# A change to a kernel

A Trainium2 kernel in Tile. Each change is traced through the code before it is run; then its result is given, and at the end why.

## The inputs

From the reference program:

~~~python
D_MODEL = 1024
BATCH = 1
SEQ = 4096
DEPTH = 1
DEC_BATCH = 8
DEC_SEQ = 16
PAST_LEN = 1024
CHUNK = 64
MIX_WIDTH = D_MODEL
POOL_WINDOWS = (2, 4, 8, 16)
POOL_GROUP_DIM = D_MODEL // 16
POOL_WIDTH = len(POOL_WINDOWS) * POOL_GROUP_DIM
POOL_HIST = max(POOL_WINDOWS) - 1
CONV_WIDTH = 3 * D_MODEL // 8
CONV_K = 3
CONV_HIST = CONV_K - 1
GMLP_WIDTH = 3 * D_MODEL // 8
GMLP_HEADS = 6
GMLP_HEAD_DIM = GMLP_WIDTH // GMLP_HEADS
GMLP_CHUNK = 128
SPLIT_SIZES = (POOL_WIDTH, POOL_WIDTH,
               CONV_WIDTH, CONV_WIDTH, CONV_WIDTH, CONV_WIDTH,
               GMLP_WIDTH, GMLP_WIDTH, GMLP_WIDTH)
PROJ_WIDTH = sum(SPLIT_SIZES)
EPS = 1e-6
kernel_name = "hybrid_pool_conv_gmlp_stream_step"
_drawn_inputs = setup_inputs
def setup_inputs(seed: int = 0) -> dict:
    key = jax.random.key(seed)
    ks = jax.random.split(key, 20)
    nrm = lambda k, s, sc: jax.random.normal(k, s, jnp.float32) * sc
    D = D_MODEL
    return {
        "x_prompt": nrm(ks[0], (BATCH, SEQ, D), 1.0),
        "x_sample": nrm(ks[1], (DEC_BATCH, DEC_SEQ, D), 1.0),
        "state_pool": nrm(ks[2], (DEPTH, DEC_BATCH, POOL_HIST, POOL_WIDTH), 1.0),
        "state_conv": nrm(ks[3], (DEPTH, DEC_BATCH, CONV_HIST, CONV_WIDTH), 1.0),
        "c_prompt": nrm(ks[4], (BATCH, D), 1.0),
        "c_sample": nrm(ks[5], (DEC_BATCH, D), 1.0),
        "norm_g": 1.0 + nrm(ks[6], (DEPTH, D), 0.05),
        "w_ada": nrm(ks[7], (DEPTH, D, 3 * D), 0.5 * D ** -0.5),
        "b_ada": nrm(ks[8], (DEPTH, 3 * D), 0.02),
        "w_in": nrm(ks[9], (DEPTH, D, PROJ_WIDTH), D ** -0.5),
        "w_pool": nrm(ks[10], (DEPTH, len(POOL_WINDOWS), POOL_GROUP_DIM, POOL_GROUP_DIM), POOL_GROUP_DIM ** -0.5),
        "pool_scale": 1.0 + nrm(ks[11], (DEPTH, POOL_WIDTH), 0.1),
        "w_conv": nrm(ks[12], (DEPTH, CONV_K, CONV_WIDTH), CONV_K ** -0.5),
        "v_norm_g": 1.0 + nrm(ks[13], (DEPTH, GMLP_WIDTH), 0.05),
        "v_norm_b": nrm(ks[14], (DEPTH, GMLP_WIDTH), 0.02),
        "w_s": nrm(ks[15], (DEPTH, GMLP_HEADS, GMLP_CHUNK, GMLP_CHUNK), GMLP_CHUNK ** -0.5),
        "b_s": 1.0 + nrm(ks[16], (DEPTH, GMLP_HEADS, GMLP_CHUNK), 0.1),
        "w_out": nrm(ks[17], (DEPTH, MIX_WIDTH, D), MIX_WIDTH ** -0.5),
        "final_norm_g": 1.0 + nrm(ks[18], (D,), 0.05),
    }
def setup_inputs(seed=0):
    import zlib
    import numpy as np
    out = dict(_drawn_inputs(seed))
    spreads = {}
    factors = {'state_pool': 3.742, 'pool_scale': 6.36, 'v_norm_b': 2.963, 'b_s': 4.077}
    for name, (base, spread) in spreads.items():
        noise = np.random.default_rng([zlib.crc32(name.encode()), seed]).standard_normal(out[name].shape)
        drawn = base * np.exp(spread * noise) if base else spread * noise
        out[name] = __import__('jax').numpy.asarray(drawn.astype(out[name].dtype))
    for name, factor in factors.items():
        out[name] = (out[name] * factor).astype(out[name].dtype)
    return out
~~~

## The kernel

This version passes the check below.

~~~python
from contextlib import ExitStack
import numpy as np
import concourse.bass as bass
import concourse.tile as tile
from concourse import mybir
from concourse._compat import with_exitstack
from concourse.masks import make_identity
F32 = mybir.dt.float32
F16 = mybir.dt.float16
BF16 = mybir.dt.bfloat16
I32 = mybir.dt.int32
AF = mybir.ActivationFunctionType
ALU = mybir.AluOpType
AX = mybir.AxisListType
P = 128
D = 1024
KT = D // P
SEQ = 4096
NB = 8
ND = 16
TB = 2
BT = TB * P
NPB = SEQ // BT
EPS = 1e-6
WINDOWS = (2, 4, 8, 16)
HIST = 15
MAGIC = 0x5F3759DF
PARTS = ((0, 0), (0, 1), (1, 0))
COLS = dict(p=0, zp=256, gb=512, gc=896, hx=1280, zc=1664, u=2048, v=2432, zg=2816)
class Blk:
    def __init__(self, i):
        self.i = i
        self.dec = i == NPB
        self.n = P if self.dec else BT
        self.tt = self.n // P
        self.last = i == NPB - 1
@with_exitstack
def trunk_kernel(ctx, tc, x, xs, xT, xsT, cT, wada, bada, badag, ng, win, winpT, wout, wpool, pscale, wconv,
                 lng, lnb, lngr, lnbr, wsT, wsS, bsr, bsS, fg, stp, stc, csel, cexp, ccnt, cinv,
                 y, ys, npp, ncp, nps, ncs, nvs):
    nc = tc.nc
    gsd = nc.dram_tensor("gate_s", (P, D), F32, kind="Internal").ap()
    pool = lambda name, bufs, **kw: ctx.enter_context(tc.tile_pool(name=name, bufs=bufs, **kw))
    wts = pool("wts", 1)
    con = pool("con", 1)
    hlp = pool("hlp", 2)
    yfp = pool("yfp", 1)
    xp = pool("xp", 4)
    tp = pool("tp", 2)
    sm = pool("sm", 3)
    psp = pool("psp", 8, space=bass.MemoryType.PSUM)
    def psum(name):
        return psp.tile([P, 512], F32, tag="ps", name=name)
    def pow2(m, inv, s):
        u = sm.tile([P, 4], I32, tag="p2u", name="p2u")[:, :m.shape[1]]
        nc.vector.tensor_scalar(u, m.bitcast(I32), 1, 0x3F800000, ALU.logical_shift_right, ALU.bitwise_and)
        nc.vector.tensor_scalar(s.bitcast(I32), u, -1, 204 * 2 ** 23, ALU.mult, ALU.add)
        nc.vector.tensor_scalar(inv.bitcast(I32), u, 50 * 2 ** 23, None, ALU.add)
    def rsqrt(v, n):
        def new(name):
            return temp(name, n) if n > 8 else sm.tile([P, n], F32, tag=name, name=name)
        t = new("rs_t").bitcast(I32)
        nc.vector.tensor_scalar(t, v.bitcast(I32), 1, None, ALU.logical_shift_right)
        r = new("rs_r")
        nc.vector.tensor_scalar(r.bitcast(I32), t, -1, MAGIC, ALU.mult, ALU.add)
        y = new("rs_y")
        nc.vector.tensor_scalar(y, v, -0.5, None, ALU.mult)
        for _ in range(3):
            q = new("rs_q")
            nc.vector.tensor_tensor(q, r, r, ALU.mult)
            nc.vector.tensor_tensor(q, q, y, ALU.mult)
            r2 = new("rs_r")
            nc.vector.scalar_tensor_tensor(r2, q, 1.5, r, ALU.add, ALU.mult)
            r = r2
        return r
    def allsum(m, n=1):
        mb = sm.tile([P, 4], BF16, tag="asum", name="asum")[:, :n]
        with nc.allow_low_precision(reason="half the exponent of the sum is all that is used"):
            nc.vector.tensor_reduce(mb, m.rearrange("p (n w) -> p n w", n=n), AX.X, ALU.add)
        ps = psum("ps_sum")[:, :n]
        nc.tensor.matmul(ps, ones, mb, start=True, stop=True)
        return ps
    def split(dst_hi, dst_lo, src, s, pool=False, alone=False):
        if alone:
            nc.scalar.activation(src, src, AF.Identity, scale=s)
            nc.scalar.copy(dst_hi, src)
            nc.gpsimd.tensor_tensor(dst_lo, src, dst_hi, ALU.subtract)
            return
        if pool:
            nc.gpsimd.tensor_scalar(dst_hi, src, s, 1.0, ALU.mult, ALU.mult)
        else:
            nc.scalar.activation(dst_hi, src, AF.Identity, scale=s)
        nc.vector.scalar_tensor_tensor(dst_lo, src, s, dst_hi, ALU.mult, ALU.subtract)
    def bound(out, src):
        junk = wide("junk").bitcast(BF16)[:, :src.shape[1] * src.shape[2]].rearrange("p (a b) -> p a b", a=src.shape[1])
        nc.scalar.activation(junk, src, AF.Square, accum_out=out)
    def absmax(out, src, axis=AX.X):
        nc.vector.tensor_reduce(out, src, axis, ALU.max, apply_absolute_value=True)
    def temp(name, n, dtype=F32):
        return tp.tile([P, BT], dtype, tag="tt", name=name, bufs=9)[:, :n]
    def wide(name):
        return tp.tile([P, 2 * BT], F32, tag="xk", name=name, bufs=3)
    def seg(ap, f=ND):
        return ap.rearrange("p (s f) -> p s f", f=f)
    ones = con.tile([P, P], BF16, name="ones")
    nc.vector.memset(ones, 1.0)
    ident = con.tile([P, P], F32, name="ident")
    make_identity(nc, ident)
    def load(ap, shape, name, queue=None):
        t = con.tile(shape, F32, name=name)
        (queue or nc.sync).dma_start(t, ap)
        return t
    c_sb = load(cT, [P, KT, 32], "c_sb", nc.scalar)
    sel = load(csel, [P, NB + 1], "sel", nc.scalar)
    ba = load(bada, [P, 24], "ba", nc.scalar)
    g_in = load(ng, [P, KT], "g_in", nc.scalar)
    def xrows(k, t):
        return xs if k.dec else x[(k.i * TB + t) * P:(k.i * TB + t + 1) * P, :]
    def load_stats(k):
        ss = sm.tile([P, k.tt], F32, tag="ss", name="ss")
        for t in range(k.tt):
            xt = xp.tile([P, D], F32, tag="x", name="xt")
            nc.sync.dma_start(xt, xrows(k, t))
            nc.scalar.activation(xt, xt, AF.Square, accum_out=ss[:, t:t + 1])
        v = sm.tile([P, k.tt], F32, tag="msq", name="msq")
        nc.vector.tensor_scalar(v, ss, 1.0 / D, EPS, ALU.mult, ALU.add)
        return rsqrt(v, k.tt)
    blocks = [Blk(i) for i in range(NPB + 1)]
    order = [(g, j) for j in range(2) for g in ("gc", "hx", "gb", "zc")] + [("v", 0)]
    order += [(g, 2) for g in ("gc", "hx", "gb", "zc")] + [(g, j) for g in ("p", "zp") for j in range(2)]
    order += [(g, j) for j in range(3) for g in ("u", "zg")]
    width = lambda f: 3 if f[0] == "v" else 1
    slot = {f: sum(map(width, order[:i])) for i, f in enumerate(order)}
    NW, AHEAD = 25, 8
    LA, SC = 5, 6
    HP = 1
    RA, FO = 2, 6
    ALT = 20
    wall = wts.tile([P, NW + 8, 2 * KT * P], F16, name="wall")
    def parts(at, n):
        return wall[:, at:at + n, :].rearrange("p n c -> p (n c)").rearrange("p (a k c) -> p a k c", a=2, k=KT)
    def raw(at, n=1):
        return wall[:, at:at + n, :].rearrange("p n c -> p (n c)").bitcast(F32).rearrange("p (k c) -> p k c", k=KT)
    def w_load(f):
        for i in range(width(f)):
            src = winpT[f[1]] if f[0] == "p" else win[COLS[f[0]] // P + f[1] + i]
            nc.sync.dma_start(raw(slot[f] + i + AHEAD), src)
    state = {"at": 0}
    nc.scalar.activation(c_sb, c_sb, AF.Silu)
    nc.vector.tensor_scalar(ba[:, 8:16], ba[:, 8:16], 1.0, None, ALU.add)
    def ada_load(ch):
        st = raw(NW + 4 * (ch % 2) if ch > 1 else 4 * ch, 4)
        cuts = (0, 4, 6, 8) if ch == 1 else (0, 4, 8)
        for a, z in zip(cuts, cuts[1:]):
            nc.sync.dma_start(st[:, a:z, :], wada[ch, :, a:z, :])
        return st
    def ada_chunk(st):
        ps = psum("ps_ada")
        for k in range(KT):
            j = 32 * (k % 4)
            nc.tensor.matmul(ps[j:j + 32, :], c_sb[:, k, :], st[:, k, :], start=k < 4, stop=k >= 4,
                             tile_position=(0, j))
        t = wide("t_ada")
        nc.scalar.copy(t, ps)
        return t
    Am = con.tile([P, KT, NB + 1], F32, name="Am")
    Bm = con.tile([P, KT, NB + 1], F32, name="Bm")
    ih = con.tile([P, 1], F32, name="ih")
    sh = con.tile([P, 1], F32, name="sh")
    def hprep(b, r):
        n = b.n
        ps = psum("ps_r")
        for t in range(b.tt):
            nc.tensor.transpose(ps[:, t * P:(t + 1) * P], r[:, t:t + 1].broadcast_to([P, P]), ident)
        h = hlp.tile([P, 2, KT, BT], F16, tag="hl", name="h")
        for k2 in range(KT // 2):
            xk = wide("xk")[:, :2 * n].rearrange("p (a b) -> p a b", a=2)
            nc.sync.dma_start(xk, xsT[:, 2 * k2:2 * k2 + 2, :] if b.dec else xT[b.i, :, 2 * k2:2 * k2 + 2, :])
            for e in range(2):
                k = 2 * k2 + e
                t = temp("ht", n)
                hi, lo = h[:, 0, k, :n], h[:, 1, k, :n]
                if not b.dec:
                    A, B = Am[:, k, NB:NB + 1], Bm[:, k, NB:NB + 1]
                    nc.vector.scalar_tensor_tensor(t, xk[:, e, :], A, ps[:, :n], ALU.mult, ALU.mult)
                    nc.scalar.activation(hi, t, AF.Identity, bias=B)
                    nc.vector.scalar_tensor_tensor(lo, t, B, hi, ALU.add, ALU.subtract)
                else:
                    sh3 = [P, NB, ND]
                    A = Am[:, k, 0:NB].unsqueeze(2).broadcast_to(sh3)
                    B = Bm[:, k, 0:NB].unsqueeze(2).broadcast_to(sh3)
                    nc.vector.tensor_tensor(seg(t), seg(xk[:, e, :]), A, ALU.mult)
                    nc.vector.tensor_tensor(t, t, ps[:, :n], ALU.mult)
                    nc.vector.tensor_tensor(seg(t), seg(t), B, ALU.add)
                    nc.scalar.copy(hi, t)
                    nc.vector.tensor_tensor(lo, t, hi, ALU.subtract)
        if b.dec:
            nc.gpsimd.tensor_copy(h[:, :, :, n:n + ND], state["tail"])
        return h
    def normalise0(x0):
        one = wide("one")[:, :P]
        nc.vector.memset(one, 1.0)
        ps = psum("ps_r")[:, :BT]
        for q in range(2):
            sq = xp.tile([P, 4, BT], F32, tag="x", name="sq")
            nc.scalar.activation(sq, x0[:, 4 * q:4 * q + 4, :], AF.Square)
            for k in range(4):
                nc.tensor.matmul(ps, one, sq[:, k, :], start=q == 0 and k == 0, stop=q == 1 and k == 3)
        v = temp("msq", BT)
        nc.vector.tensor_scalar(v, ps, 1.0 / D, EPS, ALU.mult, ALU.add)
        r = rsqrt(v, BT)
        nc.vector.tensor_tensor(x0, x0, r.unsqueeze(1).broadcast_to([P, KT, BT]), ALU.mult)
    def hprep0(x0):
        h = hlp.tile([P, 2, KT, BT], F16, tag="hl", name="h")
        with tc.high_priority():
            for k in range(KT):
                t, hi = temp("ht", BT), h[:, 0, k, :]
                A, B = Am[:, k, NB:NB + 1], Bm[:, k, NB:NB + 1]
                nc.scalar.activation(hi, x0[:, k, :], AF.Identity, scale=A, bias=B)
                nc.vector.tensor_scalar(t, x0[:, k, :], A, B, ALU.mult, ALU.add)
                (nc.gpsimd if k % 2 else nc.vector).tensor_tensor(h[:, 1, k, :], t, hi, ALU.subtract)
        return h
    w_hl, w_inv = {}, {}
    at_v = order.index(("v", 0))
    groups = [order[0:1], order[1:2]] + [order[i:i + 2] for i in range(2, at_v, 2)] + [order[at_v:at_v + 1]]
    groups += [order[i:i + 2] for i in range(at_v + 1, len(order), 2)]
    def fold(i, st):
        pss = []
        for hf in range(2):
            ps = psum("ps_fold").rearrange("p (k c) -> p k c", k=4)
            for k in range(4):
                nc.tensor.matmul(ps[:, k, :], st[:, 4 * hf + k, :], state["G"]["wpool"][:, i, :], start=True, stop=True)
            pss.append(ps)
        for hf in range(2):
            nc.scalar.copy(st[:, 4 * hf:4 * hf + 4, :], pss[hf])
    def unfold():
        m = sm.tile([P, 4], F32, tag="wm", name="wm")
        sts = []
        for i in range(2):
            st = xp.tile([P, KT, P], F32, tag="x", name="st_p")
            nc.sync.dma_start(st, win[COLS["p"] // P + i])
            bound(m[:, i:i + 1], st)
            sts.append(st)
        inv = con.tile([P, 2], F32, name="pinv")
        s = sm.tile([P, 2], F32, tag="ps", name="ps", bufs=1)
        pow2(allsum(m[:, 0:2], 2), inv, s)
        nc.vector.tensor_scalar(inv, inv, ih, None, ALU.mult)
        for i in range(2):
            w = parts(slot[("p", i)], 1)
            split(w[:, 0], w[:, 1], sts[i], s[:, i:i + 1])
            w_inv[("p", i)] = inv[:, i:i + 1]
    squares = con.tile([P, NW], F32, name="wsq")
    w_s = con.tile([P, len(order)], F32, name="w_s")
    w_i = con.tile([P, len(order)], F32, name="w_i")
    done = {"bound": 0, "scale": 0, "split": 0}
    def bound_next():
        i = done["bound"]
        f = order[i]
        for e in range(slot[f], slot[f] + width(f)):
            bound(squares[:, e:e + 1], raw(e + AHEAD))
        done["bound"] += 1
    def scale_next():
        i, n = done["scale"], len(groups[0])
        fs = groups.pop(0)
        a = slot[fs[0]]
        inv, s = w_i[:, i:i + n], w_s[:, i:i + n]
        pow2(allsum(squares[:, a:a + n * width(fs[0])], n), inv, s)
        nc.vector.tensor_scalar(inv, inv, ih, None, ALU.mult)
        done["scale"] += n
    def split_next():
        i = done["split"]
        f = order[i]
        w = parts(slot[f], width(f))
        for e in range(width(f)):
            cols = slice(e * P, (e + 1) * P)
            split(w[:, 0, :, cols], w[:, 1, :, cols], raw(slot[f] + e + AHEAD), w_s[:, i:i + 1],
                  pool=(slot[f] + e) % 4 < 3, alone=slot[f] >= ALT and slot[f] % 2 == 0)
        w_hl[f], w_inv[f] = w, w_i[:, i:i + 1]
        done["split"] += 1
    def prep_to(bounds, splits):
        while done["scale"] < min(splits, len(order)):
            scale_next()
        while done["split"] < min(splits, len(order)):
            split_next()
        while done["bound"] < min(bounds, len(order)):
            bound_next()
    def prep_after(b, f):
        if b.i:
            return
        i = order.index(f) + 1
        if i == FO:
            for e in range(2):
                fold(e, raw(slot[("p", e)] + AHEAD))
        splits = i + min(LA, RA + i)
        bounds = max(splits, splits + SC)
        at_p = order.index(("p", 0))
        if i < FO:
            bounds = min(bounds, at_p)
        if i <= FO:
            splits = min(splits, at_p)
        prep_to(bounds, splits)
    def small_weights():
        g = {}
        g["wpool"] = load(wpool, [P, 2, P], "wpool_sb")
        g["pscale"] = load(pscale, [P, 2], "pscale_sb")
        g["wconv"] = load(wconv, [P, 3, 3], "wconv_sb")
        g["stc"] = load(stc, [P, 3, NB, 2], "stc_sb")
        g["cinv"] = load(cinv, [P, 2], "cinv_sb")
        g["ccnt"] = load(ccnt, [P, 2, ND], "ccnt_sb")
        lg = load(lng, [P, 6], "lng_sb")
        lb = load(lnb, [P, 6], "lnb_sb")
        g["qh"] = con.tile([P, 3, 2], F32, name="qh")
        g["ph"] = con.tile([P, 2, HIST], F32, name="ph")
        nc.vector.memset(g["qh"], 0.0)
        nc.vector.memset(g["ph"], 0.0)
        g["lg"], g["lb"] = lg, lb
        return g
    def mixer(g, dec):
        st = xp.tile([P, 6, P], F32, tag="x", name="st_ws")
        nc.sync.dma_start(st, wsS if dec else wsT)
        if not dec:
            nc.vector.memset(st[64:128, :, 0:64], 0.0)
        m = sm.tile([P, 1], F32, tag="wsm", name="wsm", bufs=1)
        bound(m, st)
        inv = sm.tile([P, 1], F32, tag="wsi", name="wsi", bufs=1)
        s = sm.tile([P, 1], F32, tag="wss", name="wss", bufs=1)
        pow2(allsum(m), inv, s)
        w = con.tile([P, 2, 6, P], F16, tag="ws", name="ws")
        split(w[:, 0], w[:, 1], st, s)
        gc = con.tile([P, 6], F32, tag="wsg", name="wsg")
        nc.vector.tensor_scalar(gc, g["lg"], inv, 2.0 ** -10, ALU.mult, ALU.mult)
        bias = con.tile([P, 6, P], F32, tag="wsb", name="wsb")
        nc.sync.dma_start(bias, (bsS if dec else bsr).broadcast_to([P, 6, P]))
        return w, gc, bias, inv
    def mixer_bias(g):
        w, _, bias, inv = g["mixer"]
        lbs = sm.tile([P, 6], F32, tag="lbs", name="lbs", bufs=1)
        nc.vector.tensor_scalar(lbs, g["lb"], inv, None, ALU.mult)
        one = wide("one").bitcast(F16)[:, :P]
        nc.vector.memset(one, 1.0)
        for i in range(2):
            ps = psum("ps_rs")
            for a in range(2):
                nc.tensor.matmul(ps[:, 0:384], one, w[:, a, 3 * i:3 * i + 3, :], start=a == 0, stop=a == 1)
            for j in range(3):
                e = 3 * i + j
                nc.vector.scalar_tensor_tensor(bias[:, e, :], ps[:, j * P:(j + 1) * P], lbs[:, e:e + 1],
                                               bias[:, e, :], ALU.mult, ALU.add)
    def gates(hf, t, g):
        hs = slice(hf * 512, hf * 512 + 512)
        ex = wide("ex")[:, :2 * P].rearrange("p (a b) -> p a b", a=2)
        nc.sync.dma_start(ex, cexp)
        for i in range(2):
            gt = g["gp"][:, hs] if i == 0 else wide("gate_s")
            nc.sync.dma_start(gt, badag[:, hs].broadcast_to([P, 512]))
            ps = psum("ps_gate")
            nc.tensor.matmul(ps, ex[:, i, :], t, start=True, stop=True)
            nc.vector.tensor_tensor(gt, ps, gt, ALU.add)
            if i:
                nc.scalar.dma_start(gsd[:, hs], gt)
    def out_load(hf):
        m = sm.tile([P, 4], F32, tag="wom", name="wom", bufs=1)
        sts = []
        for q in range(4):
            st = xp.tile([P, 2, 512], F32, tag="x", name="st_wo")
            nc.sync.dma_start(st, wout[hf, :, 2 * q:2 * q + 2, :])
            bound(m[:, q:q + 1], st)
            sts.append(st)
        return m, sts
    def out_weights(hf, g, m, sts):
        w = parts(NW + 4 * hf, 4)
        inv = con.tile([P, 1], F32, name=f"woinv{hf}")
        s = sm.tile([P, 1], F32, tag="ws", name="ws")
        pow2(allsum(m), inv, s)
        for q in range(4):
            split(w[:, 0, 2 * q:2 * q + 2, :], w[:, 1, 2 * q:2 * q + 2, :], sts[q], s)
        g["w"].append(w)
        g["inv"].append(inv)
    def proj(b, f, h, n=None):
        n = n or b.n
        w = w_hl[f]
        ps = psum(f"z_{f[0]}")[:, :n]
        terms = [(a, c, k) for k in range(KT) for a, c in PARTS]
        if b.i == 0 and order.index(f) < 2:
            terms = [(a, c, k) for a, c in PARTS for k in range(KT)]
        for i, (a, c, k) in enumerate(terms):
            nc.tensor.matmul(ps, w[:, a, k, :], h[:, c, k, :n], start=i == 0, stop=i == 3 * KT - 1)
        prep_after(b, f)
        return ps
    def finish(b, k, a, s, ya, ym):
        (nc.gpsimd if b.i == 0 and k < 5 else nc.vector).tensor_tensor(ya[:, k, :b.n], a, s, ALU.mult)
        y_bound(k, ya[:, k, :b.n], ym, s)
    def y_bound(k, yk, ym, junk):
        nc.scalar.activation(junk, yk, AF.Square, accum_out=ym[:, k:k + 1])
    def conv_gate(b, j, h):
        ps = proj(b, ("gc", j), h)
        gc = temp("gc", b.n)
        nc.scalar.activation(gc, ps, AF.Identity, scale=w_inv[("gc", j)])
        return gc
    def conv_tile(b, j, h, ya, ym, gc=None):
        G = state["G"]
        n = b.n
        wc = G["wconv"]
        gc = gc or conv_gate(b, j, h)
        ps = proj(b, ("hx", j), h)
        ci = w_inv[("hx", j)]
        q = tp.tile([P, BT + 2], F32, tag="q", name="q", bufs=2)
        c = temp("c", n)
        if not b.dec:
            q, cv, gv, pv = q[:, :n + 2], c, gc, ps
            at = lambda i: q[:, i:i + n]
            hist = q[:, 0:2]
            nc.gpsimd.tensor_copy(hist, G["qh"][:, j, :])
        else:
            q = q[:, :NB * (ND + 2)].rearrange("p (s f) -> p s f", f=ND + 2)
            cv, gv, pv = seg(c), seg(gc), seg(ps)
            at = lambda i: q[:, :, i:i + ND]
            nc.gpsimd.tensor_copy(q[:, :, 0:2], G["stc"][:, j])
        nc.vector.scalar_tensor_tensor(at(2), pv, ci, gv, ALU.mult, ALU.mult)
        if b.dec:
            nc.scalar.dma_start(ncs[:, j], q[:, :, ND:])
        else:
            nc.gpsimd.tensor_copy(G["qh"][:, j, :], q[:, n:n + 2])
        nc.scalar.activation(cv, at(2), AF.Identity, scale=wc[:, j, 2:3])
        for i in (1, 0):
            nc.vector.scalar_tensor_tensor(cv, at(i), wc[:, j, i:i + 1], cv, ALU.mult, ALU.add)
        ps = proj(b, ("gb", j), h)
        nc.vector.scalar_tensor_tensor(c, ps, w_inv[("gb", j)], c, ALU.mult, ALU.mult)
        ps = proj(b, ("zc", j), h)
        s = temp("sz", n)
        nc.scalar.activation(s, ps, AF.Silu, scale=w_inv[("zc", j)])
        finish(b, 2 + j, c, s, ya, ym)
    def pool_in(b, i, h):
        G = state["G"]
        n = b.n
        ps = proj(b, ("p", i), h, n + ND if b.dec else n)
        wi = w_inv[("p", i)]
        d = temp("d", n)
        def ext(name):
            t = tp.tile([P, BT + 16], F32, tag="pw", name=name, bufs=5)
            return t[:, :n + 16] if not b.dec else t[:, :NB * 32].rearrange("p (s f) -> p s f", f=32)
        pe = ext("pe")
        cut = (lambda t, a, z=None: t[:, a:z]) if not b.dec else (lambda t, a, z=None: t[:, :, a:z])
        if not b.dec:
            nc.gpsimd.tensor_copy(pe[:, 1:16], G["ph"][:, i, :])
            nc.scalar.activation(pe[:, 16:], ps, AF.Identity, scale=wi)
            nc.gpsimd.tensor_copy(G["ph"][:, i, :], pe[:, n + 1:])
            dv = d
        else:
            nc.sync.dma_start(pe[:, :, 1:16], stp[:, i])
            nc.scalar.activation(pe[:, :, 16:], seg(ps[:, :n]), AF.Identity, scale=wi)
            nc.scalar.activation(G["ph"][:, i, :], ps[:, n + 1:], AF.Identity, scale=wi)
            nc.scalar.dma_start(nps[:, i], pe[:, :, 17:])
            dv = seg(d)
        depth = (2, 4)[i]
        sums, lo = [pe], 1
        for e in range(depth):
            w = 1 << e
            lo += w
            s = ext("pw")
            nc.gpsimd.tensor_tensor(cut(s, lo), cut(sums[-1], lo), cut(sums[-1], lo - w, -w), ALU.add)
            sums.append(s)
        for e, rows in ((depth - 1, slice(0, 64)), (depth, slice(64, 128))):
            s = sums[e]
            nc.vector.scalar_tensor_tensor(dv[rows], cut(s, 16)[rows], G["cinv"][rows, i:i + 1],
                                           cut(pe, 16)[rows], ALU.mult, ALU.subtract)
            if b.i == 0:
                f = sm.tile([P, ND], F32, tag="cf", name="cf", bufs=1)
                nc.vector.tensor_tensor(f[rows], s[rows, 16:32], G["ccnt"][rows, i, :], ALU.mult)
                nc.vector.tensor_tensor(d[rows, 0:ND], f[rows], pe[rows, 16:32], ALU.subtract)
        return d
    def pool_out(b, i, d, h, ya, ym):
        G = state["G"]
        n = b.n
        if b.dec:
            ps = psum("ps_pl")[:, :n]
            nc.tensor.matmul(ps, G["wpool"][:, i, :], d, start=True, stop=True)
            d = ps
        ps = proj(b, ("zp", i), h)
        s = temp("sz", n)
        nc.scalar.activation(s, ps, AF.Silu, scale=w_inv[("zp", i)])
        nc.vector.scalar_tensor_tensor(ya[:, i, :n], d, G["pscale"][:, i:i + 1], s, ALU.mult, ALU.mult)
        y_bound(i, ya[:, i, :n], ym, s)
    def gmlp_v(b, h):
        f = ("v", 0)
        w, c = w_hl[f], w_inv[f]
        if b.i == 0:
            state["cv2"] = con.tile([P, 1], F32, name="cv2")
            nc.vector.tensor_tensor(state["cv2"], c, c, ALU.mult)
        vh = tp.tile([P, 2, 6, b.tt, 64], F16, tag="vh", name="vh", bufs=1)
        st = sm.tile([P, TB, 6], F32, tag="bst", name="bst", bufs=1)
        mv = sm.tile([P, TB, 2], F32, tag="bmv", name="bmv", bufs=1)
        pss = []
        for t in range(b.tt):
            ps = psum("z_v")[:, :384]
            i = 0
            for k in range(KT):
                for a, e in PARTS:
                    nc.tensor.matmul(ps, h[:, a, k, t * P:(t + 1) * P], w[:, e, k, :], start=i == 0, stop=i == 3 * KT - 1)
                    i += 1
            nc.vector.bn_stats(st[:, t, :], ps)
            nc.vector.bn_aggr(mv[:, t, :], st[:, t, :])
            pss.append(ps)
        prep_after(b, f)
        if True:
            tt = b.tt
            var = sm.tile([P, tt], F32, tag="var", name="var", bufs=1)
            nc.vector.tensor_scalar(var, mv[:, :tt, 1], state["cv2"], EPS, ALU.mult, ALU.add)
            r = rsqrt(var, tt)
            a = sm.tile([P, tt], F32, tag="va", name="va", bufs=1)
            nb = sm.tile([P, tt], F32, tag="vb", name="vb", bufs=1)
            nc.vector.tensor_scalar(a, r, c, 2.0 ** 10, ALU.mult, ALU.mult)
            nc.vector.scalar_tensor_tensor(nb, mv[:, :tt, 0], -1.0, a, ALU.mult, ALU.mult)
            for t in range(tt):
                v = tp.tile([P, 384], F32, tag="v32", name="v32", bufs=2)
                nc.vector.tensor_scalar(v, pss[t], a[:, t:t + 1], nb[:, t:t + 1], ALU.mult, ALU.add)
                v3 = seg(v, 64)
                nc.scalar.copy(vh[:, 0, :, t, :], v3)
                nc.vector.tensor_tensor(vh[:, 1, :, t, :], v3, vh[:, 0, :, t, :], ALU.subtract)
                if b.dec:
                    gb = xp.tile([P, 2, 384], F32, tag="x", name="gb_ln")
                    nc.sync.dma_start(gb[:, 0, :], lngr.broadcast_to([P, 384]))
                    nc.sync.dma_start(gb[:, 1, :], lnbr.broadcast_to([P, 384]))
                    vn = tp.tile([P, 384], F32, tag="v32", name="vn", bufs=2)
                    nc.vector.scalar_tensor_tensor(vn, v, 2.0 ** -10, gb[:, 0, :], ALU.mult, ALU.mult)
                    nc.vector.tensor_tensor(vn, vn, gb[:, 1, :], ALU.add)
                    nc.scalar.dma_start(nvs, vn)
        return vh
    def gmlp_mix(b, i, vh):
        G = state["G"]
        ps = psum("ps_mix")
        m = temp("mix", b.n)
        w, gc, bias, _ = G["mixer"]
        for e in range(2):
            hd = 2 * i + e
            o = ps[:, e * P:(e + 1) * P]
            for n, (a, c) in enumerate(PARTS):
                st = vh[:, a, hd, :, :] if not b.dec else vh[:, a, 2 * i:2 * i + 2, 0, :]
                nc.tensor.matmul(o, st, w[:, c, hd, :], start=n == 0, stop=n == 2)
            to = slice(64 * e, 64 * e + 64)
            for t in range(b.tt):
                of = to if b.dec else slice(64 * t, 64 * t + 64)
                nc.vector.scalar_tensor_tensor(m[to, t * P:(t + 1) * P], o[of], gc[of, hd:hd + 1],
                                               bias[of, hd, :], ALU.mult, ALU.add)
        return m
    def gmlp_out(b, i, m, h, ya, ym):
        n = b.n
        ps = proj(b, ("u", i), h)
        nc.vector.scalar_tensor_tensor(m, ps, w_inv[("u", i)], m, ALU.mult, ALU.mult)
        ps = proj(b, ("zg", i), h)
        s = temp("sz", n)
        nc.scalar.activation(s, ps, AF.Silu, scale=w_inv[("zg", i)])
        finish(b, 5 + i, m, s, ya, ym)
    def in_block(b, h):
        ym = sm.tile([P, KT], F32, tag="ym", name="ym")
        if b.i == 0:
            state["O"] = O = {"w": [], "inv": [], "gp": con.tile([P, D], F32, name="gate_p")}
            O["fg"] = con.tile([P, D], F32, name="fgain")
        gc = conv_gate(b, 0, h)
        if b.i == 1:
            state["pending"]()
        ya = yfp.tile([P, KT, BT], F32, tag="y", name="ya")
        conv_tile(b, 0, h, ya, ym, gc)
        if b.i == 1:
            t = ada_chunk(state["gate"][0])
            wo = out_load(0)
        conv_tile(b, 1, h, ya, ym)
        if b.i == 1:
            gates(0, t, state["O"])
            out_weights(0, state["O"], *wo)
        vh = gmlp_v(b, h)
        if b.i == 0:
            state["G"]["mixer"] = mixer(state["G"], False)
        if b.dec:
            state["G"]["mixer"] = mixer(state["G"], True)
        if b.i == 1:
            t = ada_chunk(state["gate"][1])
            wo = out_load(1)
        if b.dec:
            ds = [pool_in(b, i, h) for i in range(2)]
        conv_tile(b, 2, h, ya, ym)
        if b.i == 1:
            gates(1, t, state["O"])
            out_weights(1, state["O"], *wo)
        if not b.dec:
            ds = [pool_in(b, i, h) for i in range(2)]
        for i in range(2):
            pool_out(b, i, ds[i], h, ya, ym)
        if b.i == 0 or b.dec:
            mixer_bias(state["G"])
        if b.i == 0:
            nc.sync.dma_start(O["fg"], fg.broadcast_to([P, D]))
        for i in range(3):
            if b.i == 0 and i == HP:
                state["h"] = hprep(blocks[1], load_stats(blocks[1]))
            m = gmlp_mix(b, i, vh)
            gmlp_out(b, i, m, h, ya, ym)
        if b.last:
            nc.scalar.dma_start(ncp, state["G"]["qh"])
            state["tail"] = con.tile([P, 2, KT, ND], F16, name="tail")
            nc.gpsimd.tensor_copy(state["tail"], h[:, :, :, BT - ND:])
            unfold()
        if b.dec:
            nc.scalar.dma_start(npp, state["G"]["ph"])
        return ya, ym
    def scale_y(ym):
        iy = sm.tile([P, 1], F32, tag="iy", name="iy")
        sy = sm.tile([P, 1], F32, tag="sy", name="sy")
        pow2(allsum(ym), iy, sy)
        return iy, sy
    def split_y(b, ya, sy):
        yh = hlp.tile([P, 2, KT, BT], F16, tag="hl", name="yh")
        for k in range(KT):
            split(yh[:, 0, k, :b.n], yh[:, 1, k, :b.n], ya[:, k, :b.n], sy)
        return yh
    def out_block(b, yh, iy, mid=None):
        O = state["O"]
        io = sm.tile([P, 2], F32, tag="io", name="io")
        for hf in range(2):
            nc.vector.tensor_tensor(io[:, hf:hf + 1], iy, O["inv"][hf], ALU.mult)
        gate = O["gp"]
        if b.dec:
            gate = xp.tile([P, D], F32, tag="x", name="gate_s")
            nc.sync.dma_start(gate, gsd)
        cuts = (0, 512, 768, D) if b.dec else (0, 512, D)
        for t in range(b.tt):
            xt = xp.tile([P, D], F32, tag="x", name="xr")
            nc.sync.dma_start(xt, xrows(b, t))
            for c0, c1 in zip(cuts, cuts[1:]):
                hf, at = c0 // 512, slice(c0 % 512, c0 % 512 + c1 - c0)
                ps = psum("ps_o")[:, :c1 - c0]
                w = O["w"][hf]
                i = 0
                for k in range(KT):
                    for a, c in PARTS:
                        nc.tensor.matmul(ps, yh[:, a, k, t * P:(t + 1) * P], w[:, c, k, at], start=i == 0, stop=i == 3 * KT - 1)
                        i += 1
                if mid and t == 1 and c0 == 0:
                    mid()
                hs = slice(c0, c1)
                nc.vector.scalar_tensor_tensor(ps, ps, io[:, hf:hf + 1], gate[:, hs], ALU.mult, ALU.mult)
                nc.vector.tensor_tensor(xt[:, hs], ps, xt[:, hs], ALU.add)
            if b.dec:
                continue
            ss = sm.tile([P, 1], F32, tag="oss", name="oss")
            junk = wide("junk")
            nc.scalar.activation(junk.bitcast(BF16), xt, AF.Square, accum_out=ss)
            v = sm.tile([P, 1], F32, tag="omsq", name="omsq")
            nc.vector.tensor_scalar(v, ss, 1.0 / D, EPS, ALU.mult, ALU.add)
            r = rsqrt(v, 1)
            nc.vector.scalar_tensor_tensor(xt, xt, r, O["fg"], ALU.mult, ALU.mult)
            nc.scalar.dma_start(y[(b.i * TB + t) * P:(b.i * TB + t + 1) * P, :], xt)
        if not b.dec:
            return
        ss = sm.tile([P, 3], F32, tag="oss3", name="oss3", bufs=1)
        for i, (c0, c1) in enumerate(zip(cuts, cuts[1:])):
            junk = wide("junk").bitcast(BF16)
            nc.scalar.activation(junk[:, c0:c1], xt[:, c0:c1], AF.Square, accum_out=ss[:, i:i + 1])
            nc.gpsimd.tensor_tensor(xt[:, c0:c1], xt[:, c0:c1], O["fg"][:, c0:c1], ALU.mult)
        v = sm.tile([P, 1], F32, tag="omsq", name="omsq")
        nc.vector.tensor_reduce(v, ss, AX.X, ALU.add)
        nc.vector.tensor_scalar(v, v, 1.0 / D, EPS, ALU.mult, ALU.add)
        r = rsqrt(v, 1)
        nc.vector.tensor_scalar(xt[:, :512], xt[:, :512], r, None, ALU.mult)
        nc.sync.dma_start(ys[:, :512], xt[:, :512])
        nc.scalar.activation(xt[:, 512:], xt[:, 512:], AF.Identity, scale=r)
        nc.scalar.dma_start(ys[:, 512:], xt[:, 512:])
    def modulate():
        chunks = (2, 3, 0, 1)
        loaded = [ada_load(2)]
        x0 = yfp.tile([P, KT, BT], F32, tag="y", name="x0")
        nc.sync.dma_start(x0, xT[0])
        loaded += [ada_load(ch) for ch in chunks[1:]]
        normalise0(x0)
        bd = sm.tile([P, 4], F32, tag="bd", name="bd", bufs=1)
        t = ada_chunk(loaded[0])
        for n, ch in enumerate(chunks):
            t_next = ada_chunk(loaded[n + 1]) if n < 3 else None
            ps = psum("ps_mod")
            pv = ps[:, 0:64].rearrange("p (a b) -> p a b", a=4)[:, :, 0:NB + 1]
            for i in range(4):
                nc.tensor.matmul(pv[:, i, :], t[:, i * P:(i + 1) * P], sel, start=True, stop=True)
            t = t_next
            half = slice(ch % 2 * 4, ch % 2 * 4 + 4)
            bias = ba[:, ch * 4:ch * 4 + 4].unsqueeze(2).broadcast_to([P, 4, NB + 1])
            M = Am if ch >= 2 else Bm
            dst = M[:, half, :]
            nc.vector.tensor_tensor(dst, pv, bias, ALU.add)
            if ch >= 2:
                gv = g_in[:, half].unsqueeze(2).broadcast_to([P, 4, NB + 1])
                nc.vector.tensor_tensor(dst, dst, gv, ALU.mult)
            absmax(bd[:, n:n + 1], dst, AX.XY)
        for n, f in enumerate(order):
            w_load(f)
            if n == 3:
                state["G"] = small_weights()
        nc.vector.scalar_tensor_tensor(bd, bd, 2048.0, bd, ALU.mult, ALU.mult)
        pow2(allsum(bd), ih, sh)
        nc.vector.tensor_scalar(Am, Am, sh, None, ALU.mult)
        nc.vector.tensor_scalar(Bm, Bm, sh, None, ALU.mult)
        return x0
    prev = None
    with tc.manual_schedule(engines={mybir.EngineType.SP}):
        x0 = modulate()
        with tc.high_priority():
            prep_to(2, 0)
            prep_to(4, 2)
        h = hprep0(x0)
        ya, ym = in_block(blocks[0], h)
        state["gate"] = [ada_load(4), ada_load(5)]
    for b in blocks:
        if b.i > 0:
            ya, ym = in_block(b, h)
        if b.i == 0:
            h = state["h"]
        elif not b.dec:
            nb = blocks[b.i + 1]
            h = hprep(nb, load_stats(nb))
        got = {}
        def mid(b=b, ya=ya, ym=ym, got=got):
            got["iy"], got["sy"] = scale_y(ym)
            if b.dec:
                got["yh"] = split_y(b, ya, got["sy"])
            elif b.i == 0:
                state["y0"] = split_y(b, ya, got["sy"]), got["iy"]
        if b.i == 0:
            state["pending"] = mid
            continue
        if b.i == 1:
            prev = (blocks[0], *state["y0"])
        out_block(*prev, mid)
        prev = (b, got["yh"] if b.dec else split_y(b, ya, got["sy"]), got["iy"])
    out_block(*prev)
def kernel(x_prompt, x_sample, state_pool, state_conv, c_prompt, c_sample, norm_g, w_ada, b_ada,
           w_in, w_pool, pool_scale, w_conv, v_norm_g, v_norm_b, w_s, b_s, w_out, final_norm_g):
    import concourse.bacc as _bacc
    import concourse.tile as _tile
    from concourse import mybir as _mybir
    from concourse.bass_utils import run_bass_kernel_spmd as _run
    f = np.asarray
    cont = np.ascontiguousarray
    xp, xs = f(x_prompt)[0], f(x_sample).reshape(NB * ND, D)
    cc = np.concatenate([f(c_sample), f(c_prompt), np.zeros((32 - NB - 1, D), np.float32)], axis=0)
    col = lambda a, n: cont(f(a).reshape(n, P).T)
    ws = f(w_s)[0]
    wsS = np.zeros((P, 6, P), np.float32)
    for s in range(NB):
        sl = slice(s * ND, s * ND + ND)
        wsS[sl, :, sl] = ws[:, :ND, :ND].transpose(2, 0, 1)
    wp = f(w_pool)[0]
    wpb = np.zeros((P, 2, P), np.float32)
    for gi in range(4):
        sl = slice((gi % 2) * 64, (gi % 2) * 64 + 64)
        wpb[sl, gi // 2, sl] = wp[gi]
    bs = f(b_s)[0]
    twice = lambda a: cont(np.concatenate([f(a).reshape(6, 64).T] * 2, axis=0))
    csel = np.zeros((P, NB + 1), np.float32)
    cexp = np.zeros((P, 2, P), np.float32)
    for j in range(4):
        csel[32 * j + np.arange(NB + 1), np.arange(NB + 1)] = 1.0
        cexp[32 * j + NB, 0, :] = 1.0
        cexp[32 * j + np.arange(P) // ND, 1, np.arange(P)] = 1.0
    win_of = np.array([[WINDOWS[2 * i + p // 64] for i in range(2)] for p in range(P)])
    cinv = (1.0 / win_of).astype(np.float32)
    ccnt = (1.0 / np.minimum(np.arange(ND)[None, None, :] + 1, win_of[:, :, None])).astype(np.float32)
    ins = dict(
        x=xp, xs=xs,
        xT=cont(xp.reshape(NPB, BT, KT, P).transpose(0, 3, 2, 1)),
        xsT=cont(xs.reshape(P, KT, P).transpose(2, 1, 0)),
        cT=cont(cc.reshape(32, KT, P).transpose(2, 1, 0)),
        wada=cont(f(w_ada)[0].reshape(KT, P, 6, 512).transpose(2, 1, 0, 3)),
        bada=col(b_ada, 24),
        badag=f(b_ada)[:, 2 * D:],
        ng=col(norm_g, KT),
        win=cont(f(w_in)[0].reshape(KT, P, 25, P).transpose(2, 1, 0, 3)),
        winpT=cont(f(w_in)[0][:, :2 * P].reshape(KT, P, 2, P).transpose(2, 3, 0, 1)),
        wout=cont(f(w_out)[0].reshape(KT, P, 2, 512).transpose(2, 1, 0, 3)),
        wpool=wpb,
        pscale=col(pool_scale, 2),
        wconv=cont(f(w_conv)[0].reshape(3, 3, P).transpose(2, 1, 0)),
        lng=twice(v_norm_g),
        lnb=twice(v_norm_b),
        lngr=f(v_norm_g),
        lnbr=f(v_norm_b),
        wsT=cont(ws.transpose(2, 0, 1)),
        wsS=wsS,
        bsr=bs.reshape(1, 6, P),
        bsS=np.tile(bs[:, :ND], (1, NB)).reshape(1, 6, P),
        fg=f(final_norm_g).reshape(1, D),
        stp=cont(f(state_pool)[0].reshape(NB, HIST, 2, P).transpose(3, 2, 0, 1)),
        stc=cont(f(state_conv)[0].reshape(NB, 2, 3, P).transpose(3, 2, 0, 1)),
        csel=csel, cexp=cexp, ccnt=ccnt, cinv=cinv,
    )
    outs = dict(y=(SEQ, D), ys=(P, D), npp=(P, 2, HIST), ncp=(P, 3, 2), nps=(P, 2, NB, HIST),
                ncs=(P, 3, NB, 2), nvs=(P, 384))
    nc = _bacc.Bacc("TRN2", target_bir_lowering=False, num_devices=1, dynamic_dma_scratch_size=1024)
    arrays, args = {}, []
    for name, a in ins.items():
        a = cont(a)
        arrays[f"in_{name}"] = a
        args.append(nc.dram_tensor(f"in_{name}", a.shape, _mybir.dt.from_np(a.dtype), kind="ExternalInput").ap())
    for name, shape in outs.items():
        args.append(nc.dram_tensor(f"out_{name}", shape, F32, kind="ExternalOutput").ap())
    with _tile.TileContext(nc, schedule_with_timeline_sim=True) as tc:
        trunk_kernel(tc, *args)
    r = _run(nc, [arrays], core_ids=[0])
    got = {name: r.results[0][f"out_{name}"] for name in outs}
    y_prompt = got["y"][None]
    y_sample = got["ys"].reshape(NB, ND, D)
    npool_p = got["npp"].transpose(2, 1, 0).reshape(1, 1, HIST, 256)
    nconv_p = got["ncp"].transpose(2, 1, 0).reshape(1, 1, 2, 384)
    npool_s = got["nps"].transpose(2, 3, 1, 0).reshape(1, NB, HIST, 256)
    nconv_s = got["ncs"].transpose(2, 3, 1, 0).reshape(1, NB, 2, 384)
    nv_s = got["nvs"].reshape(1, NB, ND, 384)
    return tuple(cont(a) for a in (y_prompt, y_sample, npool_p, nconv_p, npool_s, nconv_s, nv_s))
~~~

## The check

Each version is built for the chip and then run in the instruction-level simulator with its race detector on. The run must end, and the outputs must be finite and agree with the reference within bounds. A version can fail by a data race, a semaphore race, a deadlock, NaN or inf, wrong values, a read of memory that it has not written, or a refusal by the build. The simulator fills memory that was never written with NaN and refuses most reads of bytes that still belong to an earlier tile. Tile gives a tile its slot at its first write; tiles of one tag take their slots in the order in which the code first writes them, while other ready work may be reordered; a deadlock over slots is found when the kernel is built. The race detector takes semaphore waits and drains, with what follows from them, as order. Queue order serves between TensorE's matmuls and transposes, except in the row-tile case below; on another engine it does not order a compute instruction's write after an earlier compute instruction's read, whatever the distance. It also counts as data races, when nothing orders them, two engines on one PSUM bank and 32-partition quadrant, reads included; two matmuls from different row tiles of one tiling mode into one bank and quadrant; and two Pool instructions in which different Q7 cores both read or both write the same 16 partitions, the cores being counted from each operand's start partition. A wait on an engine's compute instruction covers its earlier compute instructions. Most reads of SBUF or PSUM bytes last written under another tensor's name are refused, padding included.

## Change 1, to the kernel above

~~~diff
--- before.py
+++ after.py
@@ -67,8 +67,11 @@
         nc.vector.tensor_scalar(y, v, -0.5, None, ALU.mult)
         for _ in range(3):
             q = new("rs_q")
-            nc.vector.tensor_tensor(q, r, r, ALU.mult)
-            nc.vector.tensor_tensor(q, q, y, ALU.mult)
+            if n == 1:
+                nc.vector.scalar_tensor_tensor(q, r, r, y, ALU.mult, ALU.mult)
+            else:
+                nc.vector.tensor_tensor(q, r, r, ALU.mult)
+                nc.vector.tensor_tensor(q, q, y, ALU.mult)
             r2 = new("rs_r")
             nc.vector.scalar_tensor_tensor(r2, q, 1.5, r, ALU.add, ALU.mult)
             r = r2
@@ -132,7 +135,7 @@
     width = lambda f: 3 if f[0] == "v" else 1
     slot = {f: sum(map(width, order[:i])) for i, f in enumerate(order)}
     NW, AHEAD = 25, 8
-    LA, SC = 5, 6
+    LA, SC = 4, 6
     HP = 1
     RA, FO = 2, 6
     ALT = 20
@@ -150,7 +153,7 @@
     nc.vector.tensor_scalar(ba[:, 8:16], ba[:, 8:16], 1.0, None, ALU.add)
     def ada_load(ch):
         st = raw(NW + 4 * (ch % 2) if ch > 1 else 4 * ch, 4)
-        cuts = (0, 4, 6, 8) if ch == 1 else (0, 4, 8)
+        cuts = (0, 4, 6, 7, 8) if ch == 1 else (0, 4, 8)
         for a, z in zip(cuts, cuts[1:]):
             nc.sync.dma_start(st[:, a:z, :], wada[ch, :, a:z, :])
         return st
@@ -212,13 +215,12 @@
         nc.vector.tensor_tensor(x0, x0, r.unsqueeze(1).broadcast_to([P, KT, BT]), ALU.mult)
     def hprep0(x0):
         h = hlp.tile([P, 2, KT, BT], F16, tag="hl", name="h")
-        with tc.high_priority():
-            for k in range(KT):
-                t, hi = temp("ht", BT), h[:, 0, k, :]
-                A, B = Am[:, k, NB:NB + 1], Bm[:, k, NB:NB + 1]
-                nc.scalar.activation(hi, x0[:, k, :], AF.Identity, scale=A, bias=B)
-                nc.vector.tensor_scalar(t, x0[:, k, :], A, B, ALU.mult, ALU.add)
-                (nc.gpsimd if k % 2 else nc.vector).tensor_tensor(h[:, 1, k, :], t, hi, ALU.subtract)
+        for k in range(KT):
+            t, hi = temp("ht", BT), h[:, 0, k, :]
+            A, B = Am[:, k, NB:NB + 1], Bm[:, k, NB:NB + 1]
+            nc.scalar.activation(hi, x0[:, k, :], AF.Identity, scale=A, bias=B)
+            nc.vector.tensor_scalar(t, x0[:, k, :], A, B, ALU.mult, ALU.add)
+            (nc.gpsimd if k % 2 else nc.vector).tensor_tensor(h[:, 1, k, :], t, hi, ALU.subtract)
         return h
     w_hl, w_inv = {}, {}
     at_v = order.index(("v", 0))
@@ -426,10 +428,14 @@
             nc.vector.scalar_tensor_tensor(cv, at(i), wc[:, j, i:i + 1], cv, ALU.mult, ALU.add)
         ps = proj(b, ("gb", j), h)
         nc.vector.scalar_tensor_tensor(c, ps, w_inv[("gb", j)], c, ALU.mult, ALU.mult)
+        if ya is None:
+            state["pending"]()
+            ya = yfp.tile([P, KT, BT], F32, tag="y", name="ya")
         ps = proj(b, ("zc", j), h)
         s = temp("sz", n)
         nc.scalar.activation(s, ps, AF.Silu, scale=w_inv[("zc", j)])
         finish(b, 2 + j, c, s, ya, ym)
+        return ya
     def pool_in(b, i, h):
         G = state["G"]
         n = b.n
@@ -502,29 +508,28 @@
             nc.vector.bn_aggr(mv[:, t, :], st[:, t, :])
             pss.append(ps)
         prep_after(b, f)
-        if True:
-            tt = b.tt
-            var = sm.tile([P, tt], F32, tag="var", name="var", bufs=1)
-            nc.vector.tensor_scalar(var, mv[:, :tt, 1], state["cv2"], EPS, ALU.mult, ALU.add)
-            r = rsqrt(var, tt)
-            a = sm.tile([P, tt], F32, tag="va", name="va", bufs=1)
-            nb = sm.tile([P, tt], F32, tag="vb", name="vb", bufs=1)
-            nc.vector.tensor_scalar(a, r, c, 2.0 ** 10, ALU.mult, ALU.mult)
-            nc.vector.scalar_tensor_tensor(nb, mv[:, :tt, 0], -1.0, a, ALU.mult, ALU.mult)
-            for t in range(tt):
-                v = tp.tile([P, 384], F32, tag="v32", name="v32", bufs=2)
-                nc.vector.tensor_scalar(v, pss[t], a[:, t:t + 1], nb[:, t:t + 1], ALU.mult, ALU.add)
-                v3 = seg(v, 64)
-                nc.scalar.copy(vh[:, 0, :, t, :], v3)
-                nc.vector.tensor_tensor(vh[:, 1, :, t, :], v3, vh[:, 0, :, t, :], ALU.subtract)
-                if b.dec:
-                    gb = xp.tile([P, 2, 384], F32, tag="x", name="gb_ln")
-                    nc.sync.dma_start(gb[:, 0, :], lngr.broadcast_to([P, 384]))
-                    nc.sync.dma_start(gb[:, 1, :], lnbr.broadcast_to([P, 384]))
-                    vn = tp.tile([P, 384], F32, tag="v32", name="vn", bufs=2)
-                    nc.vector.scalar_tensor_tensor(vn, v, 2.0 ** -10, gb[:, 0, :], ALU.mult, ALU.mult)
-                    nc.vector.tensor_tensor(vn, vn, gb[:, 1, :], ALU.add)
-                    nc.scalar.dma_start(nvs, vn)
+        tt = b.tt
+        var = sm.tile([P, tt], F32, tag="var", name="var", bufs=1)
+        nc.vector.tensor_scalar(var, mv[:, :tt, 1], state["cv2"], EPS, ALU.mult, ALU.add)
+        r = rsqrt(var, tt)
+        a = sm.tile([P, tt], F32, tag="va", name="va", bufs=1)
+        nb = sm.tile([P, tt], F32, tag="vb", name="vb", bufs=1)
+        nc.vector.tensor_scalar(a, r, c, 2.0 ** 10, ALU.mult, ALU.mult)
+        nc.vector.scalar_tensor_tensor(nb, mv[:, :tt, 0], -1.0, a, ALU.mult, ALU.mult)
+        for t in range(tt):
+            v = tp.tile([P, 384], F32, tag="v32", name="v32", bufs=2)
+            nc.vector.tensor_scalar(v, pss[t], a[:, t:t + 1], nb[:, t:t + 1], ALU.mult, ALU.add)
+            v3 = seg(v, 64)
+            nc.scalar.copy(vh[:, 0, :, t, :], v3)
+            nc.vector.tensor_tensor(vh[:, 1, :, t, :], v3, vh[:, 0, :, t, :], ALU.subtract)
+            if b.dec:
+                gb = xp.tile([P, 2, 384], F32, tag="x", name="gb_ln")
+                nc.sync.dma_start(gb[:, 0, :], lngr.broadcast_to([P, 384]))
+                nc.sync.dma_start(gb[:, 1, :], lnbr.broadcast_to([P, 384]))
+                vn = tp.tile([P, 384], F32, tag="v32", name="vn", bufs=2)
+                nc.vector.scalar_tensor_tensor(vn, v, 2.0 ** -10, gb[:, 0, :], ALU.mult, ALU.mult)
+                nc.vector.tensor_tensor(vn, vn, gb[:, 1, :], ALU.add)
+                nc.scalar.dma_start(nvs, vn)
         return vh
     def gmlp_mix(b, i, vh):
         G = state["G"]
@@ -557,10 +562,8 @@
             state["O"] = O = {"w": [], "inv": [], "gp": con.tile([P, D], F32, name="gate_p")}
             O["fg"] = con.tile([P, D], F32, name="fgain")
         gc = conv_gate(b, 0, h)
-        if b.i == 1:
-            state["pending"]()
-        ya = yfp.tile([P, KT, BT], F32, tag="y", name="ya")
-        conv_tile(b, 0, h, ya, ym, gc)
+        ya = None if b.i == 1 else yfp.tile([P, KT, BT], F32, tag="y", name="ya")
+        ya = conv_tile(b, 0, h, ya, ym, gc)
         if b.i == 1:
             t = ada_chunk(state["gate"][0])
             wo = out_load(0)
@@ -622,7 +625,7 @@
         if b.dec:
             gate = xp.tile([P, D], F32, tag="x", name="gate_s")
             nc.sync.dma_start(gate, gsd)
-        cuts = (0, 512, 768, D) if b.dec else (0, 512, D)
+        cuts = (0, 512, 896, D) if b.dec else (0, 512, D)
         for t in range(b.tt):
             xt = xp.tile([P, D], F32, tag="x", name="xr")
             nc.sync.dma_start(xt, xrows(b, t))
@@ -657,9 +660,11 @@
             junk = wide("junk").bitcast(BF16)
             nc.scalar.activation(junk[:, c0:c1], xt[:, c0:c1], AF.Square, accum_out=ss[:, i:i + 1])
             nc.gpsimd.tensor_tensor(xt[:, c0:c1], xt[:, c0:c1], O["fg"][:, c0:c1], ALU.mult)
-        v = sm.tile([P, 1], F32, tag="omsq", name="omsq")
-        nc.vector.tensor_reduce(v, ss, AX.X, ALU.add)
-        nc.vector.tensor_scalar(v, v, 1.0 / D, EPS, ALU.mult, ALU.add)
+            if i == 1:
+                v = sm.tile([P, 1], F32, tag="omsq", name="omsq")
+                nc.vector.tensor_reduce(v, ss[:, 0:2], AX.X, ALU.add)
+                nc.vector.tensor_scalar(v, v, 1.0 / D, EPS, ALU.mult, ALU.add)
+        nc.vector.scalar_tensor_tensor(v, ss[:, 2:3], 1.0 / D, v, ALU.mult, ALU.add)
         r = rsqrt(v, 1)
         nc.vector.tensor_scalar(xt[:, :512], xt[:, :512], r, None, ALU.mult)
         nc.sync.dma_start(ys[:, :512], xt[:, :512])
@@ -702,10 +707,10 @@
     prev = None
     with tc.manual_schedule(engines={mybir.EngineType.SP}):
         x0 = modulate()
-        with tc.high_priority():
-            prep_to(2, 0)
-            prep_to(4, 2)
+        prep_to(2, 0)
+        prep_to(2, 2)
         h = hprep0(x0)
+        prep_to(5, 2)
         ya, ym = in_block(blocks[0], h)
         state["gate"] = [ada_load(4), ada_load(5)]
     for b in blocks:
~~~

### Trace

**Step 1. Hunks in order.**
- `rsqrt`: for `n == 1`, two `tensor_tensor` become one `scalar_tensor_tensor(q, r, r, y, mult, mult)`; tags rs_q, rs_r, rs_y in `sm`.
- `LA` 5 to 4: how far splits of weights run ahead in block 0; touches `wall`, `squares`, `w_s`, `w_i`.
- `ada_load`: chunk 1 has cuts (0,4,6,7,8), four DMAs into `wall[4:8]`.
- `hprep0`: `tc.high_priority()` removed, same instructions.
- `conv_tile`: when `ya is None`, runs `pending` and creates `ya` (tag y, one buffer) after gb; returns `ya`.
- `gmlp_v`: `if True:` removed, indentation only.
- `in_block`: `ya` is None for block 1.
- `out_block`: decode cuts (0,512,896,1024).
- decode tail: the reduction of `ss` is cut into columns 0:2 and then column 2.
- main: `prep_to(2,0)`, `prep_to(2,2)`, `hprep0`, `prep_to(5,2)`, without high priority.

**Step 2. `rsqrt` with n == 1.** Is the operand order right? The result is (in0 op0 scalar) op1 in1 = (r·r)·y, the same as the two removed lines. `r` is a [P,1] F32 tile from `sm.tile([P, n], F32, ...)`, so it is legal as a per-partition pointer scalar. All of q, r and y start at partition 0, so the quadrant hazard that the Trainium skill describes for VectorE does not arise. r was written whole through `r.bitcast(I32)`, under the same tile, and y by `tensor_scalar(y, v, -0.5, ...)`. `q` is a fresh tile; the next line reads q and r. In each of three trips one rs_q and one rs_r are made; rs_r has three buffers and only two are alive. Trips 1, 2 and 3 read the previous r only, and the values are unchanged. Nothing wrong.

**Step 3. `LA = 4` and the prep order.** `order` has 23 entries: 0-7 conv j 0 and 1, 8 is v (slots 8-10), 9-12 conv j 2, 13-14 p, 15-16 zp, 17-22 u/zg. `groups` are [0], [1], [2,3], [4,5], [6,7], [8], [9,10], and so on.
- `prep_to(2,0)`: bounds 0 and 1.
- `prep_to(2,2)`: scales groups [0] and [1], which read `squares[:,0]` and `[:,1]`, both written; splits 0 and 1.
- `prep_to(5,2)`: bounds 2, 3, 4.
- `prep_after` i=1: splits = 1+min(4,3) = 4, bounds 10. `scale_next` runs first on [2,3]: squares 2 and 3 were written by `prep_to(5,2)`.
- i=2: splits 6, group [4,5]; bounds stand at 10.
- i=3: splits 7, group [6,7]; bounds at 12.
- i=5: splits 9, the v group reads squares 8-10; bounds at 13, where entry 8 covers slots 8-10.
- i=6: `fold` first, then splits 10 (group [9,10]), bounds 16. The cap `bounds = min(bounds, at_p)` for i < 6 holds the bounds at 13, so the p columns are bounded only after the fold.
- i=10: splits 14, group [13,14]; bounds at 19.
- i=13: splits 17, group [15,16] already scaled at i=11, bounds 23.
- i=14: splits 18, group [17,18].
- i=19: splits 23, the last.

Does any `proj` meet an unsplit weight? `w_hl[f]` for index i needs splits > i; after i projections at least i+2 are split (i=1: 4, i=2: 6, i=19: 23). The v weights (index 8) are split at i=5. No key is missing and no square is read unwritten.

**Step 4. `wall` reuse.** Split of slot s writes `wall[s]`, which held the raw of slot s-8. Slot 8 (v) overwrites raw 0, 1, 2, split earlier in code order; slot 24 overwrites raw 16. Splits still run strictly in order through `done["split"]`, and Tile tracks the write after read. Slots 0-7 overwrite ada chunks 0 and 1, whose matmuls precede in code. `state["gate"] = [ada_load(4), ada_load(5)]` writes `wall[25:33]`, raw of slots 17-24, after all 23 splits in code. Order kept.

**Step 5. `ada_load` cuts.** Pieces 0:4, 4:6, 6:7, 7:8 cover k = 0..7 once. The matmul of k=6 reads the third piece and k=7 the fourth. Each is a plain F32 copy with 128 partitions. Complete.

**Step 6. `hprep0` and the moved `prep_to`.** Priority only reorders ready work; the reads of `Am`, `Bm`, `x0` remain dependencies. Could the SP order, fixed by `manual_schedule`, close a cycle? The SP loads in `modulate` wait on ada matmuls only (slots 17-24 into `wall[25:33]`), none on splits or on `hprep0`. Bounds 2-4 wait on loads already in front on SP. Their junk tiles (tag xk, three buffers) are written and released by ACT alone. By `hprep(blocks[1])` at HP=1, i=19, all 23 splits and bounds precede, so its `xk` loads wait on nothing later. No cycle is visible.

**Step 7. `pending` inside `conv_tile`.** Block 1: gc, hx and gb projections, then `state["pending"]()`, then `yfp.tile`. Does the late call starve a slot? Tag y has one buffer: ya0 is last read by block 0's `split_y`, inside pending; ya1's first write is `finish`, after it. Tag hl has two: h0, h1, yh0; yh0 takes h0's slot, whose readers all lie in block 0. h2 comes after the block and waits for h1. Across the call only `c` is alive in tag tt (nine buffers) and no PSUM result, since gb's was consumed into `c`; `allsum` takes one of eight banks. `mid` bound `ya` and `ym` as defaults in iteration 0, so the old ones are read. `ym` has three buffers: block 1's is the second.

Is `ya` ever None at use? In block 1 the assignment precedes `finish`, and `return ya` hands it to `in_block`; for j=1 and j=2 the passed `ya` is a tile and the return is ignored. Block 0 and the rest pass a tile, so `pending` is not called again. `state["y0"]` is set before the main loop reads it after `in_block`. Closed.

**Step 8. `gmlp_v`.** The body is identical one level out. Nothing else changes.

**Step 9. Decode cuts.** c0=512: hf=1, `at` = 0:384, width 384. c0=896: `at` = 384:512, width 128. Each output fits one bank, and start/stop run per piece over 24 terms. Coverage is 0..1024. `io[:, 1:2]` and `gate[:, hs]` match.

**Step 10. Decode tail.** i=0 and i=1 write `ss[:,0]` and `ss[:,1]`. At i=1 the reduction reads only `ss[:, 0:2]`, both written; column 2 is not read as NaN. ACT then writes column 2, disjoint bytes. `v = (ss0+ss1)/D + EPS`, then `ss2·(1/D) + v`: the same mean plus EPS, EPS added once. In place on [P,1], F32, both inputs at partition 0; Tile waits for the ACT accumulator and for the previous `v`. `v` is assigned at i=1 before use, there being three pieces. GpSimd multiplies a slice after ACT's square has read it, a tracked write after read, and touches SBUF only.

**Step 11. Weighing.** No fault was found. The riskiest new access is block 1's `ya` in a one-buffer tag while `pending` reads the old one; it is closed by `state["pending"]()` standing before `yfp.tile` and before `finish`. Next is `squares[:, 2:4]`, closed by `prep_to(5, 2)` before the first `prep_after`. What remains is the scheduler's choice with the priority removed, which dependencies bound. The forecast is that the version passes.

Verdict before the run: it passes the check (chance of passing: 91 in 100).

### Result

The version passed the check.

## Why change 1 passed

A near version read memory that it had not written, or went out of bounds:

~~~text
RuntimeError: Attempt to read data for sbuf tensor wsq_101 (id: 17) accessed memory that's partially uninitialized
~~~

From that version to this one:

~~~diff
--- before.py
+++ after.py
@@ -138,5 +138,5 @@
     LA, SC = 4, 6
     HP = 1
-    RA, FO = 3, 6
+    RA, FO = 2, 6
     ALT = 20
     wall = wts.tile([P, NW + 8, 2 * KT * P], F16, name="wall")
@@ -154,5 +154,5 @@
     def ada_load(ch):
         st = raw(NW + 4 * (ch % 2) if ch > 1 else 4 * ch, 4)
-        cuts = (0, 4, 6, 8) if ch == 1 else (0, 4, 8)
+        cuts = (0, 4, 6, 7, 8) if ch == 1 else (0, 4, 8)
         for a, z in zip(cuts, cuts[1:]):
             nc.sync.dma_start(st[:, a:z, :], wada[ch, :, a:z, :])
~~~

The likeliest break is the lookahead over `squares`. `prep_to` runs its `scale_next` loop before its `bound_next` loop, so a scale may read only columns bounded by an earlier call. The rule comes from the code and from the check's rule on unwritten memory.

In this version `prep_to(5, 2)` leaves columns 0 to 4 written. At i = 1, `RA` = 2 and `LA` = 4 give splits = 1 + min(4, 3) = 4. `done["scale"]` goes from 2 to 4 on group [2,3], which reads `squares[:, 2:4]`. Bounds then reach 10. At i = 2, splits are 6 and group [4,5] reads columns that are now written.

The near version has `RA` = 3. At i = 1, splits = 1 + min(4, 4) = 5, so after group [2,3] the loop also takes [4,5] and reads `squares[:, 4:6]`. Column 5 has no writer yet. That fits "wsq_101 ... partially uninitialized": one column of the two is written. The message names the tensor, not the columns, so this pair is likely. The other differing line, the `cuts` of `ada_load`, only divides DMAs into `wall` and does not touch `wsq`.

The kernel before the change had `prep_to(4, 2)` and splits of 4 at i = 1, so it needed only columns 0 to 3.

On a chip. No chip run of this version is shown, and a pass in the simulator leaves that open.

The trace in hindsight. Step 3 decided it: it ran `prep_to` by hand and matched most of the scales to written squares, the first ones included; it passed over groups [11,12], [19,20] and [21,22], whose columns are also bounded earlier.

Two false details there, neither changing the outcome. "already scaled at i=11": at i = 11 splits are 15 and `done["scale"]` is already 15, so group [15,16] is scaled at i = 12. "at least i+2 are split": at i = 22 the cap of 23 gives i+1, which still covers the last index, 22.

The pass settles, for the simulator, step 6's doubt over removed priority and slot cycles, which rested partly on the scheduler, and step 7's late `pending`.

To carry over. When a lookahead constant or a priming call such as `prep_to(5, 2)` changes, run the first trips by hand with group sizes rounded up, and check that every column a scale reads was bounded by an earlier call.
